# A change to a kernel

A Trainium2 kernel in raw Bass. Each change is traced through the code before it is run; then its result is given, and at the end why.

## The inputs

From the reference program:

~~~python
D_MODEL = 1024
BATCH = 1
SEQ = 512
DEPTH = 1
CHUNK = 64
SSD_HEADS = 16
SSD_HEAD_DIM = 64
SSD_INNER = SSD_HEADS * SSD_HEAD_DIM
SSD_GROUPS = 2
SSD_STATE = 128
SSD_CONV = 4
SSD_SCAN_CHUNK = CHUNK
CONV_DIM = SSD_INNER + 2 * SSD_GROUPS * SSD_STATE
SB_HEADS = 16
SB_HEAD_DIM = 64
SB_INNER = SB_HEADS * SB_HEAD_DIM
SB_BLOCK = 128
N_BRANCH = 2
IN_SIZES = (SSD_INNER, CONV_DIM, SSD_HEADS, SB_INNER, SB_INNER, SB_INNER, SB_INNER, N_BRANCH * D_MODEL)
IN_COLS = sum(IN_SIZES)
EPS = 1e-6
NSA_HEADS = 8
NSA_KV_GROUPS = 2
NSA_HEAD_DIM = 64
CMP_LEN = 32
CMP_STRIDE = 16
CMP_HIDDEN = 128
SLC_LEN = 64
N_SELECT = 16
WINDOW = 512
Q_BLOCK = 128
FORCE_SCORE = 1e4
HGRN_HEADS = 4
HGRN_KEY_DIM = 128
HGRN_VAL_DIM = 128
HGRN_CHUNK = 64
D_FF = -(-8 * D_MODEL // (3 * 256)) * 256
RMS_EPS = 1e-6
NSA_WIDTH = NSA_HEADS * NSA_HEAD_DIM
NSA_KV_WIDTH = NSA_KV_GROUPS * NSA_HEAD_DIM
HGRN_KEY_WIDTH = HGRN_HEADS * HGRN_KEY_DIM
HGRN_VAL_WIDTH = HGRN_HEADS * HGRN_VAL_DIM
def setup_inputs(seed=0):
    out = dict(first_inputs(seed))
    for name, value in second_inputs(seed + 1).items():
        if name != "x":
            out[name + "_2"] = value
    return out
def setup_inputs(seed=0):
    import zlib
    import numpy as np
    out = dict(_drawn_inputs(seed))
    spreads = {}
    factors = {'b_gate': 8.0,
     'd_skip': 2.67,
     'norm_mix_2': 6.008,
     'q_norm_2': 8.0,
     'k_norm_2': 8.0,
     'cmp_pos_k_2': 3.506,
     'hgrn_lb_logits_2': 3.363,
     'hgrn_o_norm_2': 8.0,
     'norm_ffn_2': 16.727,
     'cmp_pos_v_2': 6.54}
    for name, (base, spread) in spreads.items():
        noise = np.random.default_rng([zlib.crc32(name.encode()), seed]).standard_normal(out[name].shape)
        drawn = base * np.exp(spread * noise) if base else spread * noise
        out[name] = jnp.asarray(drawn.astype(out[name].dtype))
    for name, factor in factors.items():
        out[name] = (out[name] * factor).astype(out[name].dtype)
    return out
~~~

## The kernel

This version passes the check below. Parts that the changes do not touch are left out, as marked.

~~~python
from contextlib import ExitStack
import numpy as np
import concourse.bass as bass
from concourse import mybir
ALU = mybir.AluOpType
ACT = mybir.ActivationFunctionType
AX = mybir.AxisListType
F32 = mybir.dt.float32
F32R = mybir.dt.float32r
BF16 = mybir.dt.bfloat16
U8 = mybir.dt.uint8
P = 128
T = 512
D = 1024
NT = T // P
NK = D // P
EPS = 1e-6
NEG = -1e30
HD = 64
SCALE = HD ** -0.5
# ... lines 21 to 24 left out
SH = 16
# ... lines 26 to 49 left out
def plan():
# ... lines 51 to 61 left out
    def token(w, col, kind, half, src, k0=0, kn=NK):
# ... lines 63 to 72 left out
    def turn(name, t, half):
        return ("turn", name, t, half, tile("turn", (name, t, half)))
# ... lines 75 to 108 left out
    for half in range(2):
# ... lines 110 to 126 left out
    rows_ = normed(["out1", "mix"])
# ... lines 128 to 140 left out
        levels = [("level", h, n, tile("level", (h, n))) for n in range(LEVELS + 1)] + [("hout", h, tile("hout", h))]
# ... lines 142 to 152 left out
        for half in range(2):
# ... lines 154 to 162 left out
BLOCKS, TILES, STEPS = plan()
# ... lines 164 to 180 left out
def plan_tiles():
    begun, done, ended, end = [], [], [], {}
    for s in STEPS:
# ... lines 184 to 187 left out
        elif s[0] in ("turn", "small", "smallturn", "qkturn", "level", "hout"):
            begun.append(s[-1])
            done.append(s[-1])
            if s[0] == "level":
                if s[2] > 0:
                    ended.append(level_tile(s[1], s[2] - 1))
            elif s[0] == "hout":
                ended += [level_tile(s[1], LEVELS), s[-1]]
            elif s[0] == "turn":
                end[s[-1]] = ("split", s)
            else:
                ended.append(s[-1])
    count = {"V": 0, "S": 0}
    for g in ended:
        who = READER[TILES[g][0]]
# ... lines 203 to 209 stand in the diff
        i = uses[banks] = uses.get(banks, -1) + 1
        bank[g] = banks[i % len(banks)]
        before[g] = last.get(bank[g])
        last[bank[g]] = g
    return bank, before, {g: i + 1 for i, g in enumerate(done)}, end
def level_tile(h, n):
    return TILES.index(("level", (h, n)))
# ... lines 217 to 251 left out
    order, need, last = [], {}, {}
# ... lines 253 to 276 left out
SPLITS, SPLIT_NEED = plan_splits()
PRODUCTS = [s for s in SPLITS if s[0] in ("tile", "merge")]
class Columns:
    def __init__(self, spans):
        self.spans, self.width = {}, 0
        for name, n in spans:
            self.spans[name] = slice(self.width, self.width + n)
# ... lines 284 to 288 left out
VEC = Columns([("b_gate", 16), ("conv_w", 48), ("conv_b", 12), ("dt_bias", 16), ("a_log", 16), ("d_skip", 16),
               ("q_norm", 1), ("k_norm", 3), ("lower", 8),
               ("fold_dt", SH), ("fold_gates", 24)])
CST2 = Columns([("w2", 2 * HD), ("pos", CL), ("heads", 4), ("one", 64)])
CMASK0 = 484
# ... lines 294 to 299 stand in the diff
TURNS = [s for s in SPLITS if s[0] in ("turn", "nsa")]
def block_of(kind):
    return min(n for n, b in enumerate(BLOCKS) if TILES[b["tiles"][0]][0] == kind)
def end_of(kind, i=None):
    ends = [END[g] for g, (k, j) in enumerate(TILES) if k == kind and i in (None, j)]
    return max(ends)
T_READY = [sum(s[0] == "tile" for s in PRODUCTS[:p + 1]) for p in range(len(PRODUCTS))]
def emit(nc, dram, spill, out):
    ctx = ExitStack()
    with ctx:
        def sb(name, shape, dt=F32):
            return ctx.enter_context(nc.sbuf_tensor(name, shape, dt))
        def sem(name):
            return ctx.enter_context(nc.semaphore(name))
# ... lines 314 to 330 left out
        def mem(kb, shape, of=arena):
            n = int(np.prod(shape))
            v = of[:, int(kb * 256):int(kb * 256) + n]
            assert kb * 256 + n <= ARENA, (kb, shape)
            if len(shape) == 2:
                v = v.rearrange("p (a b) -> p a b", b=shape[1])
            if len(shape) == 3:
                v = v.rearrange("p (a b c) -> p a b c", b=shape[1], c=shape[2])
            return v
# ... lines 340 to 344 left out
        bank = [ctx.enter_context(nc.psum_tensor(f"bank{i}", [P, 512], F32)) for i in range(8)]
# ... lines 346 to 354 left out
        after = cstb[:, CSTB.at("after")]
# ... lines 356 to 363 left out
        xdt = mem(48, [2, D])
        xdd = mem(56, [D])
# ... lines 366 to 369 left out
        qf = mem(0, [NK, T])
        q_hilo = mem(88, [2, T], rounded_arena)
        k_lo = mem(92, [2, T], rounded_arena)
        def k_hihi(h):
            i = h // 2
            kb = (30, 28, 30)[h] if h < 3 else 72 + 2 * (i - 1) if h % 2 else 28 if i == 2 else 72 + 2 * (i - 3)
            return mem(kb, [T], rounded_arena)
# ... lines 377 to 383 stand in the diff
        csig = mem(52, [2, T])
        cx = mem(56, [2, T])
        sgt = mem(68, [2, T])
# ... lines 387 to 396 stand in the diff
        oraw = mem(0, [NT, D])
        xres = mem(32, [NT, D])
        npost = mem(52, [D])
        xn = mem(16, [NT, D])
        x2 = mem(72, [NT, D])
# ... lines 402 to 442 left out
        nss = {"x": small(4), "y": small(8)}
# ... lines 444 to 454 left out
        s_w = [sem(f"s_w{i}") for i in range(2)]
        s_sw = sem("s_small_weights")
        s_cst, s_ident = sem("s_constants"), sem("s_identity")
        s_tri, s_hg = sem("s_decays_spread"), sem("s_hgrn_gated")
        s_x = [sem(f"s_x{t}") for t in range(NT)]
        s_row = {name: sem("s_row_" + name) for name in ROWS}
        s_yz, s_spill, s_back = sem("s_gated"), sem("s_residual_stored"), sem("s_residual_back")
        s_kc2, s_pos, s_posr = sem("s_kc_spread"), sem("s_positions_hidden"), sem("s_positions_read")
        s_hi, s_lo = sem("s_weights_hi"), sem("s_weights_lo")
        s_shi, s_slo = sem("s_small_hi"), sem("s_small_lo")
        s_blk, s_tile = sem("s_block_used"), sem("s_tile_summed")
        s_end = {"V": sem("s_tile_read_v"), "S": sem("s_tile_read_s")}
        s_split = sem("s_chunk_split")
        s_round = sem("s_chunk_rounded")
        s_sg = sem("s_sigmoid")
        s_conv, s_csig, s_cx = sem("s_conv"), sem("s_conv_sigmoid"), sem("s_conv_silu")
        s_aux = sem("s_aux_summed")
        s_auxend = {"V": sem("s_aux_read_v"), "S": sem("s_aux_read_s")}
        s_ss, s_rec, s_rt, s_norm = sem("s_squares"), sem("s_mean"), sem("s_root"), sem("s_normed")
# ... lines 474 to 480 stand in the diff
        s_res, s_zero = sem("s_residual"), sem("s_zero")
        s_vc, s_ac, s_pc = sem("s_vector_chain"), sem("s_scalar_chain"), sem("s_pool_chain")
        s_out = sem("s_stored")
        s_hid4, s_hidz = sem("s_hidden_repeated"), sem("s_hidden_zero")
        s_late, s_hc = sem("s_late_constants"), sem("s_hgrn_constants")
        s_hid, s_gelu, s_kc, s_kct, s_kcr, s_vcd = (sem("s_hidden"), sem("s_gelu"), sem("s_kc"), sem("s_kc_turned"),
                                                    sem("s_kc_read"), sem("s_vc_ready"))
        s_cqk, s_cs, s_ce, s_cp, s_ctr, s_cpt = (
            sem("s_cmp_logits"), sem("s_cmp_shifted"), sem("s_cmp_exp"), sem("s_cmp_weights"), sem("s_cmp_turned"),
            sem("s_cmp_wT"))
        s_nqk, s_nmx, s_np, s_nw, s_ntr, s_npt, s_npv, s_nm = (
            sem("s_nsa_logits"), sem("s_nsa_max"), sem("s_nsa_exp"), sem("s_nsa_weights"), sem("s_nsa_turned"),
            sem("s_nsa_wT"), sem("s_nsa_summed"), sem("s_nsa_out"))
        s_nf, s_pads = sem("s_nsa_factors"), sem("s_nsa_pads_zero")
        s_hlb, s_hlev = sem("s_lower"), sem("s_hgrn_operands")
# ... lines 496 to 509 left out
        def ended(g):
            who, n = END[g]
            if who == "split":
                return s_split, SPLITS.index(n) + 1
            return s_end[who], n
# ... lines 515 to 530 left out
        def _(sp):
# ... lines 532 to 537 left out
            sp.dma_start(swraw[:, 0:NK * SH], dram["w_dt"]).then_inc(s_sw, 16)
            for n in range(NB):
                for i in range(2):
                    if n >= 1:
                        sp.wait_ge(s_lo, 2 * n + i - 1)
                    cols = piece(n, i)
                    sp.dma_start(wraw[i][:, 0:cols.stop - cols.start], dram["wblk"][n][:, cols]).then_inc(s_w[i], 16)
# ... lines 545 to 551 left out
                if n == LATE:
                    sp.wait_ge(s_pv, SH * NT)
# ... lines 554 to 571 left out
                if n == block_of("out2"):
                    sp.wait_ge(*ended(tile_of("hout", HH - 1)))
                    sp.wait_ge(s_split, SPLITS.index(("nsa", UNITS + NSA_LAG)) + 1)
# ... lines 575 to 577 left out
            for half in range(2):
                for t in range(NT):
                    sp.wait_ge(*ended(LAST_DOWN + 4 * half + t))
                    cols = slice(512 * half, 512 * half + 512)
                    sp.dma_start(by_token(out)[:, t, cols], x2[:, t, cols]).then_inc(s_out, 16)
            sp.wait_ge(s_out, 16 * 2 * NT)
        @block.tensor
        def _(pe):
            def mm(o, lhsT, rhs, start, stop, **kw):
                return nc.tensor.matmul(o, lhsT, rhs, start=start, stop=stop, **kw)
# ... lines 588 to 593 stand in the diff
                    pe.wait_ge(s_auxend[who], n)
                return bank[4 + AUX.slot(key)]
            split = [0]
            def need_split(n):
                if n > split[0]:
                    pe.wait_ge(s_split, n)
# ... lines 600 to 630 left out
            def turn(name, t, half, g):
                src = {"x": xt, "y": xs, "mix": xn, "hgrn": mixt, "ffn": xn}[name]
# ... lines 633 to 659 left out
            def qkturn(i, g):
                pe.wait_ge(s_norm, norm_no("qk", NT - 1))
                free_bank(g)
                for t in range(NT):
                    src = qn_[:, t, i, :] if i < 4 else kst[:, t, P * (i - 4):P * (i - 4) + P]
# ... lines 665 to 697 left out
            def cmp(qt, i):
                if i == 0:
                    pe.wait_ge(s_kcr, 1)
                    if qt == 0:
                        pe.wait_ge(s_vcd, 1)
                        pe.wait_ge(*ended(tile_of("turn_qk", 5)))
                    if qt >= 1:
                        pe.wait_ge(s_cs, qt)
                    for h in range(NH):
                        g, r = divmod(h, 4)
                        rows_ = slice(HD * g, HD * g + HD)
# ... lines 709 to 719 left out
            def nsa(u):
                def turned(v, b):
# ... lines 722 to 729 left out
                    for b_ in both:
                        for kb in range(kend // P):
                            o = kend * b_ + P * kb if kend <= 256 else P * kb
                            last = nc.tensor.transpose(bank[BANK_WT][:, o:o + P], np_[v % 3][:, b_, P * kb:P * kb + P], ident)
                    last.then_inc(s_ntr, len(both))
                def summed(v, b):
                    qt, h = divmod(v, NH)
                    out_ = bank[BANK_O]
# ... lines 738 to 744 stand in the diff
                        mm(out_[:, :], identb, zerob[:, 0:1].to_broadcast([P, 512]), True, False, skip_group_check=True)
                        for g in range(NG):
                            for r in range(4):
                                mm(out_[HD * g:HD * g + HD, P * r:P * r + P], vcd[:, g, r, :], cpT[:, qt, g, :],
                                   False, False, skip_group_check=True)
                    pe.wait_ge(s_npt, 2 * v + b + 1)
                    g, r = divmod(h, 4)
                    o = out_[:, P * r:P * r + P]
                    for kb in range(qt + 1):
                        end = kb == qt and b == 1 and h == NH - 1
                        last = mm(o, vpad[:, kb, b, HD * g:HD * g + P],
                                  npT[:, b, P * kb:P * kb + P], False, end, skip_group_check=True)
                    last.then_inc(s_npv, 1)
                v, w = u - NSA_LAG, u - NSA_LAG - 1
                if u < UNITS:
# ... lines 760 to 768 left out
                    if kend <= 256:
                        ps = bank[BANK_LOGITS + u % 2][:, 0:2 * kend].rearrange("p (a b) -> p a b", b=kend)
                        mm(ps, qT[:, r, P * qt:P * qt + P], kpad[g][:, :, 0:kend], True, False)
                        mm(ps[:, :, kend - P:kend], identb, after.unsqueeze(1).to_broadcast([P, 2, P]), False, True)                            .then_inc(s_nqk, 2)
                    else:
                        for b in range(2):
                            ps = nsa_logits(u, b)
                            mm(ps, qT[:, r, P * qt:P * qt + P], kpad[g][:, b, 0:kend], True, False)
                            mm(ps[:, kend - P:kend], identb, after, False, True).then_inc(s_nqk, 1)
# ... lines 778 to 785 left out
            def level(h, n, g):
# ... lines 787 to 794 left out
                elif w < P:
                    up = lambda ap: ap.rearrange("p (a b c) -> p a b c", b=2, c=w)[:, :, 1, :]
                    rows_ = HD if w == HD else P
# ... lines 798 to 808 left out
            def hout(h, g):
                pe.wait_ge(*ended(level_tile(h, LEVELS)))
                pe.wait_ge(*ended(tile_of("hi", (NT - 1, 0))))
# ... lines 812 to 822 left out
            def xturn(c):
                pe.wait_ge(s_cx, c + 1)
                ps = free_aux(("xturn", c))
                src = cx[:, c % 2, :] if c < 8 else bct[:, c - 8, :]
# ... lines 827 to 829 left out
            def ssd_decay():
# ... lines 831 to 833 left out
                mm(ps[:, 64:128], ones, adt, True, True).then_inc(s_aux, 1)
            def ssd(c, part):
                ts = slice(P * c, P * c + P)
                def y_diag(j):
                    pe.wait_ge(s_attn, 4 * c + j + 1)
                    if j == 0:
                        pe.wait_ge(s_xd, 2 * c + 1)
                        if c >= 1:
                            pe.wait_ge(s_y, c)
# ... lines 843 to 853 left out
                if part < 4:
# ... lines 855 to 860 left out
                    mm(ps[:, :], ones_r, b_lo[:, n % 4, :], False, True).then_inc(s_aux, 1)
                    if part >= 1:
                        y_diag(part - 1)
                if part == 4:
                    if c > 0:
                        pe.wait_ge(s_st, 2 * c)
                        for g in range(2):
                            ps = free_aux(("y_off", c, g))
                            mm(ps[:, :], bct[:, 2 + g, ts], state[:, g, :], True, True).then_inc(s_aux, 1)
# ... lines 870 to 876 left out
            def stick(u):
                if u < SH * NT:
                    h, qt = divmod(u, NT)
                    kend = P * (qt + 1)
                    if u >= 2:
                        pe.wait_ge(s_sig, u - 1)
# ... lines 883 to 886 left out
                    if u == 0:
                        pe.wait_ge(*end_sem("v"))
                        need_split(max(SPLITS.index(x) for x in SPLITS if x[:2] == ("turn", "y")) + 1)
                    queries = q_hilo[:, h % 2, P * qt:P * qt + P]
                    mm(ps[:, 0:kend], queries, k_hihi(h)[:, 0:kend], True, False)
                    mm(ps[:, 0:kend], queries, k_lo[:, h % 2, 0:kend], False, False)
# ... lines 893 to 899 stand in the diff
                        last = nc.tensor.transpose(bank[BANK_WT][:, P * kb:P * kb + P], sb_w[:, v % 3, P * kb:P * kb + P], ident)
                    last.then_inc(s_tr, 1)
                v = u - SB_LAG - 1
                if 0 <= v < SH * NT:
# ... lines 904 to 913 stand in the diff
                if s[0] == "gemm":
                    gemm(*s[1:])
                if s[0] == "turn":
                    turn(*s[1:])
                if s[0] == "small":
                    small_block(s[1], s[2], SH if s[1] == "dt" else 24)
                if s[0] == "smallturn":
                    small_turn(s[1], s[2], SH if s[1] == "dt" else 24)
# ... lines 922 to 944 left out
        def _(act):
# ... lines 946 to 951 left out
            def round_weights(n, i):
# ... lines 953 to 957 left out
                cols = piece(n, i)
                A(whi[n % 2][:, cols], wraw[i][:, 0:cols.stop - cols.start], ACT.Copy).then_inc(s_hi, 1)
            def round_small(kind):
                cols = NK * (SH if kind == "dt" else 24)
# ... lines 962 to 965 left out
                A(halves_of_small(cols)[:, :, 0, :], small_by_chunk(cols), ACT.Copy).then_inc(s_shi, 1)
            def sigmoid(g, kind, i):
                k = SIG_TILES.index(g)
                if k >= 2:
                    o = SIG_TILES[k - 2]
                    act.wait_ge(*ended(o + CONSUMER[TILES[o][0]]))
# ... lines 972 to 976 left out
            def conv_sigmoid(i):
# ... lines 978 to 980 left out
                A(csig[:, i % 2, :], cacc[:, i % 2, :], ACT.Sigmoid).then_inc(s_csig, 1)
            def tile(g):
# ... lines 983 to 995 left out
                if kind in SIGMOID:
                    if kind == "z" and i == (0, 0):
                        act.wait_ge(s_y, NT)
# ... lines 999 to 1004 left out
                if kind == "kv":
                    src = ps[:, :].rearrange("p (a b c) -> p a b c", b=2, c=P)
                    pair = lambda ap: ap.rearrange("p (a b) -> p a b", b=P)
                    A(pair(kst[:, i[0], :]), src[:, :, 0, :], ACT.Copy)
                    A(vpad[:, i[0], :, 0:HD], src[:, :, 1, 0:HD], ACT.Copy)
                    A(vpad[:, i[0], :, P:P + HD], src[:, :, 1, HD:P], ACT.Copy).then_inc(s_end["S"], 1)
                if kind == "qn":
                    A(qt_[:, i[0], :], ps[:, :], ACT.Copy).then_inc(s_end["S"], 1)
                if kind == "kcv":
                    A(kcf[:, i, :], ps[:, :], ACT.Copy).then_inc(s_end["S"], 1)
                    if i == 1:
                        act.wait_ge(*ended(g))
                        for g_ in range(NG):
                            for later in range(2):
                                act.dma_start(kc2[HD * later:HD * later + HD, :, g_, 0:T - later],
                                              kcf[HD * g_:HD * g_ + HD, :, later:T]).then_inc(s_kc2, 16)
                if kind == "hi":
                    A(hit[:, i[0], :], ps[:, :], ACT.Copy).then_inc(s_end["S"], 1)
                if kind == "k":
                    A(kf[:, i, :], ps[:, :], ACT.Copy).then_inc(s_end["S"], 1)
                if kind == "q":
                    A(qf[:, i, :], ps[:, :], ACT.Copy).then_inc(s_end["S"], 1)
# ... lines 1027 to 1032 stand in the diff
                    if i == (0, 0):
                        act.wait_ge(s_mg, NK)
                    link(A(sgt[:, 0, :], ps[:, :], ACT.Square, accum_out=sso[:, 2 * t + half:2 * t + half + 1]))
                    act.sem_inc(s_end["S"], 1)
            def root(name, t):
                act.wait_ge(s_rec, NORMS.index((name, t)) + 1)
                a, n = norm_cols(name, t)
                r = nss[name][0:32 if name == "kc" else P, a:a + n]
                A(r, r, ACT.Sqrt).then_inc(s_rt, 1)
            def norm(name, t):
# ... lines 1043 to 1046 left out
                if name == "mix":
                    act.wait_ge(s_norm, norm_no("out1", t))
                if name == "ffn":
                    act.wait_ge(*ended(tile_of("out2", (t, 1))))
                src, junk = {"x": (xt, junks["x"]), "y": (xs, junks["y"]), "mix": (xres, xn), "ffn": (x2, xn)}.get(name, (0, 0))
# ... lines 1052 to 1058 stand in the diff
            def turn(name, t, half, g):
                act.wait_ge(s_tile, DONE[g])
                A(ACTS[FILLS[name]][0][:, 4 * half:4 * half + 4, P * t:P * t + P],
                  bank[BANK[g]][:, :].rearrange("p (a b) -> p a b", b=P), ACT.Copy).then_inc(s_round, 1)
            def stack(h, i):
                own, other = head_rows(h)
                if h >= 2 and i == 0:
                    act.wait_ge(s_qk, NT * (h - 1))
# ... lines 1067 to 1070 left out
                    A(k_hihi(h)[other, :], kf[own, h // 2, :], ACT.Copy).then_inc(s_khi, 1)
                if i == 2:
                    A(q_hilo[own, h % 2, :], qf[own, h // 2, :], ACT.Copy).then_inc(s_khi, 1)
            def stick(u):
                if u < SH * NT:
# ... lines 1076 to 1088 stand in the diff
                if 0 <= v < SH * NT:
                    kend = P * (v % NT + 1)
                    act.wait_ge(s_tr, v + 1)
                    if v >= 2:
                        act.wait_ge(s_pv, v - 1)
                    A(sb_wT[:, v % 2, 0:kend], bank[BANK_WT][:, 0:kend], ACT.Copy).then_inc(s_wT, 1)
            def dt_part(i):
                if i == 1:
                    act.wait_ge(s_dte, 1)
                    A(t64[1], t64[1], ACT.Exp).then_inc(s_ex, 1)
                    A(aexp, V("a_log", 0, SH), ACT.Exp).then_inc(s_ex, 1)
# ... lines 1100 to 1102 left out
            def small_gates(g):
                act.wait_ge(s_tile, DONE[g])
                A(gl, bank[BANK[g]][:, 0:96], ACT.Sigmoid).then_inc(s_end["S"], 1)
            def compress(i):
# ... lines 1107 to 1114 left out
                if i == 3:
                    act.wait_ge(s_kct, 1)
                    A(kcT, bank[4][:, 0:32], ACT.Copy, scale=V("k_norm", 0)).then_inc(s_kcr, 1)
# ... lines 1118 to 1124 left out
            def nsa(u):
# ... lines 1126 to 1139 left out
                if u < UNITS:
# ... lines 1141 to 1144 left out
                    for b in range(2):
                        A(np_[u % 3][:, b, 0:kend], nsa_logits(u, b), ACT.Exp,
                          bias=nmx[:, 2 * u + b:2 * u + b + 1], accum_out=nsum[:, 2 * u + b:2 * u + b + 1]).then_inc(s_np, 1)
# ... lines 1148 to 1154 left out
            for s in STEPS:
                if s == ("apply", "x", NT - 1):
                    round_small("dt")
                if s[0] == "small":
# ... lines 1159 to 1162 left out
                    cols = 2 * SH if s[1] == "dt" else 48
                    if s[1] == "gates":
                        act.wait_ge(s_hlb, 1)
                        A(lbs, lbs, ACT.Sigmoid).then_inc(s_hlb, 1)
                        act.wait_ge(s_norm, norm_no("qk", NT - 1))
                    A(small_t[s[1]][0:cols, :], bank[BANK[s[2]]][0:cols, :], ACT.Copy).then_inc(s_end["S"], 1)
# ... lines 1169 to 1178 left out
                if s[0] == "qkturn":
                    i, g = s[1:]
                    act.wait_ge(s_tile, DONE[g])
                    if i < 4:
                        A(qT[:, i, :], bank[BANK[g]][:, :], ACT.Copy, scale=V("q_norm")).then_inc(s_end["S"], 1)
# ... lines 1184 to 1245 left out
        def _(dve):
# ... lines 1247 to 1257 left out
            def rest_of_weights(n, i):
# ... lines 1259 to 1261 left out
                cols = piece(n, i)
                v.tensor_tensor(wlo[n % 2][:, cols], wraw[i][:, 0:cols.stop - cols.start], f32(whi[n % 2][:, cols]),
                                ALU.subtract).then_inc(s_lo, 1)
            def rest_of_small(kind):
                dve.wait_ge(s_shi, 1 if kind == "dt" else 2)
                cols = SH if kind == "dt" else 24
                v.tensor_tensor(halves_of_small(cols)[:, :, 1, :], small_by_chunk(cols), f32(halves_of_small(cols)[:, :, 0, :]),
                                ALU.subtract).then_inc(s_slo, 1)
            def conv(i, g):
                dve.wait_ge(*ended(g))
# ... lines 1272 to 1289 left out
            def tile(g):
# ... lines 1291 to 1298 left out
                if kind == "z":
                    t, half = i
                    sg = sgt[:, SIG_TILES.index(g) % 2, :]
                    y = xs[:, t, 512 * half:512 * half + 512]
# ... lines 1303 to 1305 left out
                    dve.wait_ge(s_yz, 4 * half + t + 1)
                    dve.sem_inc(s_end["V"], 1)
                if kind in ("y_ssd", "y_sb"):
                    dve.wait_ge(s_tile, DONE[g])
                    k = SIG_TILES.index(g - 1)
# ... lines 1311 to 1316 stand in the diff
                        v.tensor_tensor(mg[:, i, :], mg[:, i, :], sg, ALU.add).then_inc(s_mg, 1)
                        dve.wait_ge(s_mg, i + 1)
                        dve.sem_inc(s_end["V"], 1)
                if kind == "hg":
                    dve.wait_ge(*sigmoid_ready(g))
                    link(v.tensor_tensor(hgt[:, i[0], :], ps[:, :], sgt[:, SIG_TILES.index(g) % 2, :], ALU.mult))
# ... lines 1323 to 1325 left out
                if kind == "hq":
# ... lines 1327 to 1343 left out
                if kind in ("out2", "down"):
                    t, half = i if kind == "out2" else (i[0], i[1][1])
# ... lines 1346 to 1349 left out
                    v.tensor_tensor(x, x, ps[:, :], ALU.add).then_inc(s_end["V"], 1)
# ... lines 1351 to 1355 left out
                if kind == "ff_up":
                    p = PRODUCTS.index(("tile", g))
                    dve.wait_ge(s_tile, DONE[g])
                    sg = sgt[:, SIG_TILES.index(g - 1) % 2, :]
# ... lines 1360 to 1363 left out
                    v.tensor_tensor(b_lo[:, i[1], :], tt[:, p % 2, :], f32(b_hi[:, i[1], :]), ALU.subtract).then_inc(s_split, 1)
                if kind == "z_sb":
                    k = SIG_TILES.index(g)
                    p = PRODUCTS.index(("tile", g))
# ... lines 1368 to 1374 stand in the diff
                    dve.sem_inc(s_end["V"], 1)
                    dve.wait_ge(s_tround, p + 1)
                    v.tensor_tensor(b_lo[:, i, :], tt[:, p % 2, :], f32(b_hi[:, i, :]), ALU.subtract).then_inc(s_split, 1)
            def norm(name, t):
                a, n = norm_cols(name, t)
                r = nss[name][0:32 if name == "kc" else P, a:a + n]
                w = {"y": 512, "qk": HD, "kc": HD, "hgrn": P}.get(name, D)
                if name == "out1":
                    dve.wait_ge(*ended(tile_of("out1", (t, 1))))
                    link(v.tensor_tensor(r, sso[:, 2 * t:2 * t + 1], sso[:, 2 * t + 1:2 * t + 2], ALU.add))
                elif name in SQUARED:
                    dve.wait_ge(s_ss, sum(x[0] in SQUARED for x in NORMS[:norm_no(name, t)]))
                elif name == "qk":
                    if t == 0:
                        dve.wait_ge(s_spill, 16 * NT)
                    dve.wait_ge(*ended(tile_of("kv", (t, 0))))
                    dve.wait_ge(*ended(tile_of("qn", (t, 0))))
# ... lines 1392 to 1400 left out
                else:
                    dve.wait_ge(*ended(tile_of("hout", HH - 1)))
# ... lines 1403 to 1406 left out
            def apply(name, t):
# ... lines 1408 to 1418 left out
                if name in ("mix", "ffn"):
                    src = {"mix": xres, "ffn": x2}[name]
# ... lines 1421 to 1439 left out
            def split_turned(s, dst, chunks, t, bank_):
                ts = slice(P * t, P * t + P)
                hi, lo = ACTS[dst]
                dve.wait_ge(s_round, TURNS.index(s) + 1)
                v.tensor_tensor(lo[:, chunks, ts], bank_[:, :].rearrange("p (a b) -> p a b", b=P), f32(hi[:, chunks, ts]),
                                ALU.subtract).then_inc(s_split, 1)
# ... lines 1446 to 1448 left out
            def compress(i):
                if i == 0:
                    v.memset(hid, 0.0).then_inc(s_hidz, 1)
                    dve.wait_ge(s_gelu, 2)
                    for g in range(NG):
                        v.tensor_copy(hid4[:, g, :, :], hid[:, 1, g, :].unsqueeze(1).to_broadcast([P, 4, 32])).then_inc(s_hid4, 1)
# ... lines 1455 to 1463 left out
            def cmp(qt, i):
# ... lines 1465 to 1467 left out
                gate = gl[:, 24 * qt:24 * qt + 24].rearrange("p (a b) -> p b a", b=3)[:, 0, :]
                if i == 0:
# ... lines 1470 to 1478 left out
                    v.tensor_tensor(n3, n3, mx.unsqueeze(2).to_broadcast([P, NH, NCMP]), ALU.subtract).then_inc(s_cs, 1)
                if i == 1:
# ... lines 1481 to 1487 left out
                    v.tensor_tensor(s3, s3, sm.unsqueeze(2).to_broadcast([P, NH, 32]), ALU.mult).then_inc(s_cp, 1)
            def nsa(u):
# ... lines 1490 to 1510 left out
                if o >= 0 and o % NH == NH - 1:
                    split_turned(("nsa", u), "B", slice(0, 4), o // NH, bank[BANK_O])
                    dve.wait_ge(s_split, SPLITS.index(("nsa", u)) + 1)
                    dve.sem_inc(s_nm, 1)
            def level(h, n):
# ... lines 1516 to 1544 left out
            def read(h, n):
# ... lines 1546 to 1548 left out
                if (h, n) != (0, 0):
                    dve.wait_ge(*ended(level_tile(h, n - 1) if n else level_tile(h - 1, LEVELS)))
                if n == 0:
                    if h > 0:
                        dve.wait_ge(s_tile, DONE[tile_of("hout", h - 1)])
# ... lines 1554 to 1587 left out
            def dt_end():
                dve.wait_ge(s_ex, 3)
                link(v.tensor_tensor(dt_, t64[0], t64[1], ALU.add))
                v.scalar_tensor_tensor(adt.rearrange("p (a b) -> p a b", b=SH), dt_.rearrange("p (a b) -> p a b", b=SH),
                                       -1.0, aexp.unsqueeze(1).to_broadcast([P, NT, SH]), ALU.mult, ALU.mult).then_inc(s_dt, 1)
# ... lines 1593 to 1608 left out
            def ssd(c, part):
# ... lines 1610 to 1614 left out
                if part < 4:
                    dve.wait_ge(s_auxend["S"], AUX.ends[AUX.at[("decay", c, part)]][1])
                    e = ee[:, part % 2, :, :]
                    v.tensor_tensor(e, e, sc[:, part // 2, :].unsqueeze(1).to_broadcast([P, 4, P]), ALU.mult).then_inc(s_attn, 1)
                if part == 4:
# ... lines 1620 to 1635 left out
                    ins.then_inc(s_y, 1)
# ... lines 1637 to 1650 left out
            def stack(h, i):
                own, other = head_rows(h)
                if i == 0:
                    dve.wait_ge(s_khi, 3 * h + 1)
                    v.tensor_tensor(k_lo[own, h % 2, :], kf[own, h // 2, :], f32(k_hihi(h)[own, :]), ALU.subtract).then_inc(s_klo, 1)
                else:
                    dve.wait_ge(s_khi, 3 * h + 3)
                    v.tensor_tensor(q_hilo[other, h % 2, :], qf[own, h // 2, :], f32(q_hilo[own, h % 2, :]), ALU.subtract)\
                        .then_inc(s_klo, 1)
# ... lines 1660 to 1687 stand in the diff
                if s[0] == "norm":
                    norm(*s[1:])
                if s[0] == "apply":
                    apply(*s[1:])
                if s[0] == "turn":
                    split_turned(s, FILLS[s[1]], slice(4 * s[3], 4 * s[3] + 4), s[2], bank[BANK[s[4]]])
# ... lines 1694 to 1698 left out
                if s[0] == "pos":
                    v.tensor_scalar(V("q_norm"), V("q_norm"), SCALE, None, ALU.mult)
                    v.tensor_tensor(lbs, V("lower", 0, 4), V("lower", 4, 4), ALU.subtract).then_inc(s_hlb, 1)
# ... lines 1702 to 1731 left out
                if s[0] == "merge":
                    c = s[1]
                    dve.wait_ge(s_tround, PRODUCTS.index(s) + 1)
                    v.tensor_tensor(a_lo[:, c, :], mg[:, c, :], f32(a_hi[:, c, :]), ALU.subtract).then_inc(s_split, 1)
        @block.gpsimd
        def _(pool):
            g_ = nc.gpsimd
# ... lines 1739 to 1749 left out
            for s in STEPS:
# ... lines 1751 to 1757 left out
                if s[0] == "ssd" and s[2] == 0:
# ... lines 1759 to 1766 left out
                    g_.tensor_tensor(h16(xdt[:, c % 2, :]), h16(xs[:, c, :]), bc(dt_), ALU.mult).then_inc(s_xd, 1)
                    if 1 <= c:
                        pool.wait_ge(s_st, 2 * c)
                    if c < NT - 1:
                        g_.tensor_tensor(h16(xdd), h16(xs[:, c, :]), bc(dtend), ALU.mult).then_inc(s_pc, 1)
                        pool.wait_ge(s_pc, c + 1)
                    pool.wait_ge(s_xd, 2 * c + 1)
                    g_.tensor_tensor(h16(xs[:, c, :]), h16(xs[:, c, :]), V("d_skip", 0, SH).unsqueeze(2).to_broadcast([P, SH, HD]),
                                     ALU.mult).then_inc(s_xd, 1)
                if s[0] == "pos":
                    pool.wait_ge(s_norm, norm_no("mix", NT - 1))
                    g_.memset(vpad[:, :, :, HD:P], 0.0).then_inc(s_pads, 1)
                    g_.memset(kpad[0], 0.0).then_inc(s_pads, 1)
                    g_.memset(kpad[1], 0.0).then_inc(s_pads, 1)
                if s[0] == "nsa" and 1 <= s[1] <= UNITS:
                    u = s[1] - 1
                    w = np_[u % 3][:, :, 0:P * (u // NH + 1)]
# ... lines 1784 to 1795 stand in the diff
    order = np.arange(2 * NH * HD)
    order[:NH * HD] = order[:NH * HD].reshape(NG, 4, HD).transpose(1, 0, 2).reshape(-1)
    w = {"w_in": (w_in[0],), "gate_ssd": (w_in[0], w_ssd_proj[0]), "gate_sb": (w_in[0], w_sb_proj[0]), "w_out": (w_out[0],),
         "w_in_2": (w_in_2[0],), "w_out_2": (w_out_2[0][order],), "w_gate_up": (w_gate_up_2[0],), "w_down": (w_down_2[0],)}
    blk = np.zeros((NB, P, BLK), w_in.dtype)
    for n, b in enumerate(BLOCKS):
        src = w[b["w"]]
        parts = []
        for i, (c0, cn) in enumerate(b["spans"]):
            m = src[min(i, len(src) - 1)]
# ... lines 1806 to 1808 left out
    cols = lambda a: a.reshape(-1, P).T
# ... lines 1810 to 1865 left out
~~~

## The check

Each version is built for the chip and then run in the instruction-level simulator with its race detector on. The run must end, and the outputs must be finite and agree with the reference within bounds. A version can fail by a data race, a semaphore race, a deadlock, NaN or inf, wrong values, a read of memory that it has not written, or a refusal by the build. The simulator fills memory that was never written with NaN and refuses most reads of bytes that still belong to an earlier tile.

## Change 1, to the kernel above

~~~diff
--- before.py
+++ after.py
@@ -203,7 +203,8 @@
         count[who] += 1
         end[g] = (who, count[who])
     bank, before = {}, {}
-    groups = {"turn": (4, 6, 7), "dt": (7,), "level": (2, 3), "hout": (2, 3), "turn_qk": (2, 3), "hq": (0, 1), "hf": (0, 1)}
+    groups = {"turn": (4, 6, 7), "dt": (7,), "level": (2, 3), "hout": (2, 3), "turn_qk": (2, 3), "hq": (0, 1), "hf": (0, 1),
+              "gate": (0, 1, 2), "y_ssd": (0, 1, 2)}
     uses, last = {}, {}
     for g in begun:
         banks = groups.get(TILES[g][0], (0, 1, 2, 3))
@@ -294,6 +295,7 @@
 ARENA = 24576
 STAT = 628
 BANK_LOGITS, BANK_WT, BANK_O = 4, 6, 7
+BANKS_STICK = (7, 3)
 LATE = min(n for n, b in enumerate(BLOCKS) if TILES[b["tiles"][0]][0] == "z_sb") + 1
 LAST_DOWN = len(TILES) - 8
 MERGE_AFTER = max(n for n, b in enumerate(BLOCKS) if b["w"] == "gate_sb")
@@ -377,7 +379,7 @@
         def head_rows(h):
             return slice(HD * (h % 2), HD * (h % 2) + HD), slice(HD * (1 - h % 2), HD * (1 - h % 2) + HD)
         vt = mem(32, [NT, D])
-        junks = {"x": mem(0, [NT, D]), "y": mem(52, [NT, D])}
+        junks = {"x": mem(0, [NT, D]), "y": mem(60, [2, 512])}
         rows = {"x": mem(64, [D]), "y": mem(48, [D]), "mix": mem(80, [D]), "ffn": mem(0, [D])}
         craw = mem(0, [2, T])
         cacc = mem(48, [2, T])
@@ -387,10 +389,10 @@
         adt_hi, adt_lo = b_hi[:, 4, 0:64], b_lo[:, 4, 0:64]
         ones_r = b_hi[:, 5, 0:P]
         sb_sig = mem(48, [2, T])
-        sb_fail = mem(52, [2 * 516])
+        sb_fail = mem(52, [2, T])
         sb_w = mem(57, [3, T])
         sb_wT = mem(63, [2, T])
-        zeros = mem(67.5, [1])
+        v_before = [mem(52, [NT, 512]), mem(16, [NT, 512])]
         small_t = {"dt": mem(12, [T]), "gates": mem(10, [T])}
         tt = mem(48, [2, T])
         mg = mem(16, [NK, T])
@@ -474,7 +476,8 @@
         s_dt, s_dte, s_ex = sem("s_dt"), sem("s_dt_exp"), sem("s_decays")
         s_xd = sem("s_x_dt")
         s_attn, s_yd, s_y, s_st = sem("s_ssd_attn"), sem("s_y_diag"), sem("s_y_read"), sem("s_state")
-        s_qk, s_sig, s_scan, s_wgt = sem("s_logits"), sem("s_sb_sigmoids"), sem("s_sb_products"), sem("s_sb_weights")
+        s_qk, s_sig, s_scan = sem("s_logits"), sem("s_sb_sigmoids"), sem("s_sb_sums")
+        s_vz, s_vs, s_dv = sem("s_before_first_zero"), sem("s_values_shifted"), sem("s_value_steps")
         s_tr, s_wT, s_pv, s_o = sem("s_sb_turned"), sem("s_sb_wT"), sem("s_sb_summed"), sem("s_sb_out")
         s_khi, s_klo, s_kz = sem("s_stacks_rounded"), sem("s_stacks_rest"), sem("s_stacks_zero")
         s_t, s_tround, s_mg = sem("s_product"), sem("s_product_rounded"), sem("s_merged")
@@ -588,6 +591,8 @@
             def free_bank(g):
                 if BEFORE[g] is not None:
                     pe.wait_ge(*ended(BEFORE[g]))
+                if TILES[g][0] == "z_sb":
+                    pe.wait_ge(s_o, SH)
             def free_aux(key):
                 if AUX.before(key):
                     who, n = AUX.before(key)
@@ -738,7 +743,7 @@
                     if h == 0 and b == 0:
                         if qt == 0:
                             pe.wait_ge(s_cpt, NT)
-                            pe.wait_ge(s_zero, 2)
+                            pe.wait_ge(s_zero, 1)
                             pe.wait_ge(s_pads, 3)
                         else:
                             pe.wait_ge(s_nm, qt)
@@ -893,7 +898,7 @@
                     mm(ps[:, kend - P:kend], identb, strict, False, True).then_inc(s_qk, 1)
                 v = u - SB_LAG
                 if 0 <= v < SH * NT:
-                    pe.wait_ge(s_wgt, v + 1)
+                    pe.wait_ge(s_scan, v + 1)
                     if v >= 1:
                         pe.wait_ge(s_wT, v)
                     for kb in range(v % NT + 1):
@@ -904,10 +909,12 @@
                     h, qt = divmod(v, NT)
                     pair = slice(P * (h // 2), P * (h // 2) + P)
                     pe.wait_ge(s_wT, v + 1)
-                    if v >= 1:
-                        pe.wait_ge(s_o, v)
+                    if qt == 0:
+                        pe.wait_ge(s_dv, 1 + h // 8)
+                        if h >= 2:
+                            pe.wait_ge(s_o, h - 1)
                     for kb in range(qt + 1):
-                        last = mm(bank[BANK_O][:, P * (v % 4):P * (v % 4) + P], vt[:, kb, pair],
+                        last = mm(bank[BANKS_STICK[h % 2]][:, P * qt:P * qt + P], vt[:, kb, pair],
                                   sb_wT[:, v % 2, P * kb:P * kb + P], kb == 0, kb == qt)
                     last.then_inc(s_pv, 1)
             for s in STEPS:
@@ -1027,6 +1034,12 @@
                 if kind == "v":
                     t, half = i
                     A(vt[:, t, 512 * half:512 * half + 512], ps[:, :], ACT.Copy).then_inc(s_end["S"], 1)
+                    if t == NT - 1:
+                        cols = slice(512 * half, 512 * half + 512)
+                        act.wait_ge(*ended(g))
+                        act.wait_ge(s_vz, half + 1)
+                        act.dma_start(v_before[half][1:P, :, :], vt[0:P - 1, :, cols]).then_inc(s_vs, 16)
+                        act.dma_start(v_before[half][0:1, 1:NT, :], vt[P - 1:P, 0:NT - 1, cols]).then_inc(s_vs, 16)
                 if kind == "out1":
                     t, half = i
                     A(oraw[:, t, 512 * half:512 * half + 512], ps[:, :], ACT.Copy)
@@ -1052,7 +1065,7 @@
                 if name == "y":
                     for g in range(2):
                         cols = slice(512 * g, 512 * g + 512)
-                        last = A(junk[:, t, cols], src[:, t, cols], ACT.Square, accum_out=nss[name][:, 2 * t + g:2 * t + g + 1])
+                        last = A(junk[:, g, :], src[:, t, cols], ACT.Square, accum_out=nss[name][:, 2 * t + g:2 * t + g + 1])
                     last.then_inc(s_ss, 1)
                 elif name in SQUARED:
                     A(junk[:, t, :], src[:, t, :], ACT.Square, accum_out=nss[name][:, t:t + 1]).then_inc(s_ss, 1)
@@ -1076,13 +1089,12 @@
                     kend = P * (u % NT + 1)
                     act.wait_ge(s_qk, u + 1)
                     if u >= 2:
-                        act.wait_ge(s_wgt, u - 1)
+                        act.wait_ge(s_scan, u - 1)
+                    if u == 0:
+                        act.wait_ge(s_dv, 1)
                     ps = bank[BANK_LOGITS + u % 2]
-                    f0 = 516 * (u % 2)
-                    if u < 2:
-                        act.wait_ge(s_zero, 1)
                     A(sb_sig[:, u % 2, 0:kend], ps[:, 0:kend], ACT.Sigmoid, scale=SCALE)
-                    A(sb_fail[:, f0 + 512 - kend:f0 + 512], ps[:, 0:kend], ACT.Sigmoid, scale=-SCALE).then_inc(s_sig, 1)
+                    A(sb_fail[:, u % 2, 0:kend], ps[:, 0:kend], ACT.Sigmoid, scale=-SCALE).then_inc(s_sig, 1)
                     if u % NT < 3 and u // NT + 1 < SH:
                         stack(u // NT + 1, u % NT)
                 v = u - SB_LAG
@@ -1311,6 +1323,8 @@
                     dve.wait_ge(*sigmoid_ready(g - 1))
                     sg = sgt[:, k % 2, :]
                     if kind == "y_ssd":
+                        if i == 0:
+                            dve.wait_ge(s_dv, 2)
                         v.tensor_tensor(mg[:, i, :], ps[:, :], sg, ALU.mult).then_inc(s_end["V"], 1)
                     else:
                         link(v.tensor_tensor(sg, ps[:, :], sg, ALU.mult))
@@ -1368,7 +1382,7 @@
                     dve.wait_ge(*sigmoid_ready(g))
                     if i == 0:
                         dve.wait_ge(s_tr, SH * NT)
-                        dve.wait_ge(s_o, SH * NT)
+                        dve.wait_ge(s_o, SH)
                     link(v.tensor_tensor(sgt[:, k % 2, :], ps[:, :], sgt[:, k % 2, :], ALU.mult))
                     v.tensor_tensor(tt[:, p % 2, :], qf[:, i, :], sgt[:, k % 2, :], ALU.mult).then_inc(s_t, 1)
                     dve.wait_ge(s_t, T_READY[p])
@@ -1660,28 +1674,23 @@
             def stick(u):
                 if u < SH * NT:
                     kend = P * (u % NT + 1)
-                    f0 = 516 * (u % 2)
                     if u % NT in (1, 3) and u // NT + 1 < SH:
                         stack(u // NT + 1, u % NT // 2)
                     if u == 0:
-                        for i in range(2):
-                            v.memset(sb_fail[:, 516 * i + 512:516 * i + 513], 1.0)
-                        v.memset(zeros, 0.0).then_inc(s_zero, 1)
-                        dve.wait_ge(s_zero, 1)
                         v.memset(zerob[:, :], 0.0).then_inc(s_zero, 1)
                     dve.wait_ge(s_sig, u + 1)
                     if u >= 3:
                         dve.wait_ge(s_tr, u - 2)
                     w = sb_w[:, u % 3, 0:kend]
-                    fail = sb_fail[:, f0 + 513 - kend:f0 + 513]
-                    v.tensor_tensor_scan(w[:, ::-1], fail[:, ::-1], zeros.to_broadcast([P, kend]), 1.0, ALU.mult, ALU.add)\
+                    fail, sig = sb_fail[:, u % 2, 0:kend], sb_sig[:, u % 2, 0:kend]
+                    v.tensor_tensor_scan(w[:, ::-1], fail[:, ::-1], sig[:, ::-1], 0.0, ALU.mult, ALU.add)\
                         .then_inc(s_scan, 1)
                 o = u - SB_LAG - 1
-                if 0 <= o:
-                    h, qt = divmod(o, NT)
+                if 0 <= o and o % NT == NT - 1:
+                    h = o // NT
                     rows_ = slice(HD * (h % 2), HD * (h % 2) + HD)
                     dve.wait_ge(s_pv, o + 1)
-                    v.tensor_copy(qf[rows_, h // 2, P * qt:P * qt + P], bank[BANK_O][rows_, P * (o % 4):P * (o % 4) + P]).then_inc(s_o, 1)
+                    v.tensor_copy(qf[rows_, h // 2, :], bank[BANKS_STICK[h % 2]][rows_, :]).then_inc(s_o, 1)
             for s in STEPS:
                 if s == ("apply", "x", NT - 1):
                     rest_of_small("dt")
@@ -1784,12 +1793,18 @@
                     pool.wait_ge(s_nf, u + 1)
                     g_.tensor_tensor(w, w, f2[:, 2 * (u % 2):2 * (u % 2) + 2].unsqueeze(2).to_broadcast(list(w.shape)), ALU.mult)\
                         .then_inc(s_nw, 1)
-                if s[0] == "sb" and s[1] < SH * NT:
-                    u = s[1]
-                    kend = P * (u % NT + 1)
-                    pool.wait_ge(s_scan, u + 1)
-                    w = sb_w[:, u % 3, 0:kend]
-                    g_.tensor_tensor(w, w, sb_sig[:, u % 2, 0:kend], ALU.mult).then_inc(s_wgt, 1)
+                if s[0] == "stack":
+                    turned = max(SPLITS.index(x) for x in SPLITS if x[:2] == ("turn", "y")) + 1
+                    for half in range(2):
+                        if half == 1:
+                            pool.wait_ge(s_split, turned)
+                        else:
+                            pool.wait_ge(s_y, NT)
+                        g_.memset(v_before[half][0:1, 0, :], 0.0).then_inc(s_vz, 1)
+                    for half in range(2):
+                        steps_ = vt[:, :, 512 * half:512 * half + 512]
+                        pool.wait_ge(s_vs, 32 * (half + 1))
+                        g_.tensor_tensor(steps_, steps_, v_before[half], ALU.subtract).then_inc(s_dv, 1)
 def lay_out(x, norm_pre, w_in, b_gate, conv_w, conv_b, dt_bias, a_log, d_skip, ssd_norm, w_ssd_proj, w_sb_proj,
             w_out, norm_post, norm_mix_2, w_in_2, q_norm_2, k_norm_2, cmp_pos_k_2, cmp_pos_v_2, cmp_k_w1_2, cmp_k_w2_2,
             cmp_v_w1_2, cmp_v_w2_2, hgrn_lb_logits_2, hgrn_o_norm_2, w_out_2, norm_ffn_2, w_gate_up_2, w_down_2):
~~~

### Trace

1. Hunks in order.
 - Groups: "gate" and "y_ssd" tiles keep to banks 0 to 2.
 - `BANKS_STICK = (7, 3)`: accumulators alternate by head.
 - `junks["y"]`: 52..68 KiB becomes `mem(60, [2, 512])`, 60..64.
 - `sb_fail` becomes [2, T] at 52..56; `zeros` goes; `v_before` sits at 52..60 and 16..24.
 - Semaphores: `s_wgt` goes; `s_vz`, `s_vs`, `s_dv` come.
 - PE: z_sb waits `s_o` at SH; the nsa wait on `s_zero` drops to 1; transposes wait `s_scan`; the value product uses bank 7 or 3 and waits `s_dv`.
 - ACT: two DMAs per half of v; the y squares reuse junk; stick writes plain `sb_fail`.
 - DVE: y_ssd waits `s_dv` 2, z_sb waits `s_o` SH, the scan takes `sig`, one copy per head.
 - Pool: the sb multiply goes; the "stack" step zeroes, waits and subtracts.

2. Is the algebra equal? The old weight is w_j = sig_j times the product of fail_k for k > j. The new scan runs backward from 0.0: C_j = fail_j*C_(j+1) + sig_j. With fail = 1 - sig, C_j is the sum of w_k for k >= j, so w_j = C_j - C_(j+1). Then the sum of w_j v_j equals the sum of C_j (v_j - v_(j-1)), with v before the first equal to zero. Masked keys give sig 0 and fail 1, so C is 0 there. The algebra holds.

3. Is the shifted copy right? Token P*t + p is `vt[p, t]`. The first DMA gives `v_before[half][1:P, :, :]` from rows 0..126. The second gives row 0, t = 1..3, from row 127, t = 0..2. The memset fills row 0, t = 0. Elements: 127*4 + 3 + 1 = 512 token rows, so every byte is written before the subtract. The three destinations are disjoint. The source was copied by ACT, and `act.wait_ge(*ended(g))` stands before the DMAs.

4. Stick memory. `v_before[0]` covers 52..60, under `sb_fail` (52..56) and `sb_w` (57..63). ACT at u = 0 waits `s_dv` 1 before writing `sb_fail`, and DVE writes `sb_w` only after `s_sig`. Pool's subtract of half 0 has therefore finished with 52..60. `v_before[1]` covers 16..24, which `mg[:, 0..3]` reuses; `dve.wait_ge(s_dv, 2)` at y_ssd i = 0 closes that. The old owners at 52..60 include `xdt` and `xdd`; the memset waits `s_y` NT. The DMAs wait `s_vz`, so they follow it. The owners in the omitted arena lines cannot be checked.

5. Stick banks. Head 0 writes bank 7 in four 128-column slices, head 1 bank 3, head 2 bank 7 again. At h = 2, qt = 0, PE waits `s_o` 1, which DVE raises after `s_pv` 4 and its copy of head 0. At h = 15 it waits `s_o` 14, heads 0..13. DVE's read of one bank thus meets PE writes only in the other. Does the `start` of qt = 1 damage qt = 0? The Trainium skill's PSUM page says the first-matmul flag clears bits of the bank and not its data, and earlier slices receive no further accumulation. Closed. Bank 3 after the last head: z_sb waits `s_o` 16, heads all copied. Whether PE's z_sb gemm comes after the last sb step lies in omitted `plan` lines. The same goes for the last bank-3 tile before head 1.

6. Stick counts. `s_scan` at v + 1 feeds the transpose of v; before, `s_wgt` did. ACT at u >= 2 waits `s_scan` u - 1, so the scan of u - 2 has read both `sb_sig` and `sb_fail` slots. DVE at u >= 3 waits `s_tr` u - 2 before reusing the `sb_w` slot. `s_zero` now has one increment here, from `zerob`, matching nsa's wait for 1. The copy at o = 3, 7, ..., 63 makes 16 `s_o` increments, matching SH. `qf` for head h is overwritten after all four value products, and so after its logits and stack copies. Values: h < 8 reads columns below 512, the half guarded by `s_dv` 1; h >= 8 waits 2, since `1 + h // 8` is 2. Closed.

7. Junk of y. ACT now writes `junk[:, g, :]` again for each t, where each t had its own area. Is the rewrite ordered? Both writers are ACT, whose queue the skill calls strict FIFO, and nobody reads the junk. A root step between the norms might add a wait, but their order is in the omitted plan. This remains a small doubt only.

8. `s_vz`. Pool increments it twice, memset 0 then memset 1, and ACT waits 1 for half 0 and 2 for half 1. Could ACT's wait hang? Memset 1 needs all y splits, and ACT itself performs the y turns. If ACT met v (3, 1) before those turns, the wait would never end. The step order is left out, so no finding is drawn.

9. `s_vs`. ACT issues for half 0 two DMAs, each `.then_inc(s_vs, 16)`, and later for half 1 two more on the same semaphore. The total is 64. Pool does `pool.wait_ge(s_vs, 32 * (half + 1))`: 32 for half 0, 64 for half 1. What keeps half 1's DMAs from being in flight at the first wait? Half 1 needs `ended(g)` of tile (3, 1) and `s_vz` 2. Pool raises `s_vz` to 2 in its first loop, before it waits for 32 in the second. Neither event follows from completion of half 0's DMAs. ACT's wait on `s_dv` 1 comes only at stick u = 0, and nothing printed makes ACT wait `s_vs`.

10. By hand: DMA a and b of half 0 and c and d of half 1 may all be outstanding. If a has given 16, c can give the other 16 while b is still landing; 32 is then reached without row 0 of `v_before[0]`. Does issue from one queue help? The Trainium skill's DMA page says completion is not FIFO per issuing engine, and that two DMAs in flight sharing a semaphore let an intermediate wait pass early. It also notes that HWDGE gives the unused part of 16 at once; d, with a single source partition, does not name partition 0 of half 0 yet counts equally. The wait for 64 is sound, being the full total. The wait for 32 has increments from different DMAs able to meet it.

11. Contrast within the kernel: `s_x[t]` and `s_row` give one semaphore per load, `s_w[i]` is reloaded only after `s_lo`, and `s_spill` and `s_out` are awaited at 16*NT and 16*2*NT, which look like totals. The intermediate wait on `s_vs` has no such guard.

12. Weighing. The algebra, slots and bank alternation hold. The hazard met first is Pool's wait for 32 on `s_vs`, as half 1's transfers are not ordered behind it. In timing, half 0 may well have landed long before, so values could come out right, and a checker that treats one queue as ordered would accept it. Unseen step order leaves smaller risks of deadlock. The forecast is a semaphore race, with moderate confidence.

Verdict before the run: it fails with a semaphore race (chance of passing: 42 in 100).

### Result

The version failed with a semaphore race.

~~~text
SemaphoreRace: Activation (I-8656) increments semaphore 154:s_values_shifted from 32 to 48 and is not ordered after Pool (I-13081)'s wait for it >= 32, which can be met by Activation (I-8617) (incremented it to 16), Activation (I-8618) (incremented it to 32) and also by Activation (I-8618) (incremented it to 32) and this update: on hardware the wait may pass after either.
~~~

## Trying a fix

Steps 9 and 10 found it: Activation's I-8617 and I-8618 are half 0's two DMAs (16, 32), I-8656 half 1's first (32 to 48), and Pool's I-13081 is the wait for 32. Each half needs its own semaphore; making Activation wait would hold its queue.

~~~diff
--- before.py
+++ after.py
@@ -478,5 +478,6 @@
         s_attn, s_yd, s_y, s_st = sem("s_ssd_attn"), sem("s_y_diag"), sem("s_y_read"), sem("s_state")
         s_qk, s_sig, s_scan = sem("s_logits"), sem("s_sb_sigmoids"), sem("s_sb_sums")
-        s_vz, s_vs, s_dv = sem("s_before_first_zero"), sem("s_values_shifted"), sem("s_value_steps")
+        s_vz, s_dv = sem("s_before_first_zero"), sem("s_value_steps")
+        s_vs = [sem(f"s_values_shifted{i}") for i in range(2)]
         s_tr, s_wT, s_pv, s_o = sem("s_sb_turned"), sem("s_sb_wT"), sem("s_sb_summed"), sem("s_sb_out")
         s_khi, s_klo, s_kz = sem("s_stacks_rounded"), sem("s_stacks_rest"), sem("s_stacks_zero")
@@ -1039,6 +1040,6 @@
                         act.wait_ge(*ended(g))
                         act.wait_ge(s_vz, half + 1)
-                        act.dma_start(v_before[half][1:P, :, :], vt[0:P - 1, :, cols]).then_inc(s_vs, 16)
-                        act.dma_start(v_before[half][0:1, 1:NT, :], vt[P - 1:P, 0:NT - 1, cols]).then_inc(s_vs, 16)
+                        act.dma_start(v_before[half][1:P, :, :], vt[0:P - 1, :, cols]).then_inc(s_vs[half], 16)
+                        act.dma_start(v_before[half][0:1, 1:NT, :], vt[P - 1:P, 0:NT - 1, cols]).then_inc(s_vs[half], 16)
                 if kind == "out1":
                     t, half = i
@@ -1804,5 +1805,5 @@
                     for half in range(2):
                         steps_ = vt[:, :, 512 * half:512 * half + 512]
-                        pool.wait_ge(s_vs, 32 * (half + 1))
+                        pool.wait_ge(s_vs[half], 32)
                         g_.tensor_tensor(steps_, steps_, v_before[half], ALU.subtract).then_inc(s_dv, 1)
 def lay_out(x, norm_pre, w_in, b_gate, conv_w, conv_b, dt_bias, a_log, d_skip, ssd_norm, w_ssd_proj, w_sb_proj,
~~~

Each semaphore now receives exactly two increments of 16, and its only printed wait is for 32, the full total, so no other DMA can meet it. One more semaphore is used, and space is likely. The remaining risk is a fault that this race hid, above all in arena memory or bank reuse whose owners stand in left-out lines. Chance of passing: 80 in 100.

The patched version passed the check.

The pass confirms that full-count waits on one semaphore per half remove the race, and the added semaphore built. That is a cure, though the patched version was not run on a chip. It gives up only one more semaphore, and both halves' copies may still overlap. The forecast's doubts about arena memory and banks guessed at left-out lines; the pass raised neither.

## Why change 1 failed

An increment that a wait does not count is safe if it is ordered after that wait, or after the increments the wait counts. Half 1's transfers are ordered after neither. The waits and `s_vs` came with the change, and the message shows that no other line orders half 1's first transfer.

On a chip the early pass can come sooner than the trace computed. By the rule for k on the Trainium skill's DMA page, 127 partitions give k = 1 and the outer 3 of the second transfer gives k = 3, if the instructions carry those dims. Then 15 + 13 = 28 arrive at once, and half 1's first transfer adds 15: 43, before any data lands. The subtract could read `v_before[0]` unfilled and rewrite `vt` while it is being copied (not run).

The trace in hindsight. The verdict before the run was right. Step 9 decided it and step 10 showed how 32 is met early. Step 10 used the first transfers of each half and left the row-0 one missing; the message names the other combination. Both follow from the same rule. Step 10 cited the early part of the 16 but did not compute it. Step 8's hang doubt and the bank and arena doubts of steps 4 and 5 rested on omitted lines; the patched version leaves those lines alone and passes, which settles them for the simulator. Step 7's junk doubt is settled in the same way. Step 11's contrast with `s_x[t]` and `s_row` rested on loads that are left out.

To carry over. When a wait asks for less than the total that a semaphore receives, from DMAs or from several engines, check that every increment which the wait does not count is ordered after that wait, or after the increments which it counts; otherwise order it so, or give each awaited group its own semaphore and wait for its full count.
